# A change to a kernel

A Trainium2 kernel in raw Bass for eight cores. Each change is traced through the code before it is run; then its result is given, and at the end why.

## The inputs

From the reference program:

~~~python
D_MODEL = 1024
BATCH = 1
SEQ = 512
DEPTH = 1
N_META = 16
CHUNK = 64
PAD = CHUNK - N_META
M_HEADS = 4
R_HEADS = 4
HEAD_DIM = D_MODEL // (M_HEADS + R_HEADS)
M_WIDTH = M_HEADS * HEAD_DIM
R_WIDTH = R_HEADS * HEAD_DIM
MIX_WIDTH = M_WIDTH + R_WIDTH
PROJ_WIDTH = 4 * M_WIDTH + 4 * R_WIDTH + 2 * M_HEADS
PEER_HEADS = 8
PEER_KEYS = 128
PEER_EXPERTS = PEER_KEYS * PEER_KEYS
PEER_TOPK = 16
PEER_QDIM = 256
PEER_TOKEN_BLOCK = 256
ROPE_BASE = 10000.0
EPS = 1e-6
kernel_name = "hymba_mlstm_retnet_peer_block"
F32 = jnp.float32
_drawn_inputs = setup_inputs
def setup_inputs(seed: int = 0) -> dict:
    key = jax.random.key(seed)
    ks = jax.random.split(key, 16)
    nrm = jax.random.normal
    x = nrm(ks[0], (BATCH, SEQ, D_MODEL), F32)
    meta_tokens = nrm(ks[1], (N_META, D_MODEL), F32)
    norm1_w = 1.0 + 0.01 * nrm(ks[2], (DEPTH, D_MODEL), F32)
    w_in = nrm(ks[3], (DEPTH, D_MODEL, PROJ_WIDTH), F32) * D_MODEL ** -0.5
    i_bias = 0.1 * nrm(ks[4], (DEPTH, M_HEADS), F32)
    f_bias = jnp.linspace(3.0, 6.0, M_HEADS, dtype=F32)[None, :] + 0.01 * nrm(ks[5], (DEPTH, M_HEADS), F32)
    gate_bias = jnp.concatenate([i_bias, f_bias], axis=-1)
    m_norm_w = 1.0 + 0.01 * nrm(ks[6], (DEPTH, M_WIDTH), F32)
    r_norm_w = 1.0 + 0.01 * nrm(ks[7], (DEPTH, R_WIDTH), F32)
    w_out = nrm(ks[8], (DEPTH, MIX_WIDTH, D_MODEL), F32) * MIX_WIDTH ** -0.5
    norm2_w = 1.0 + 0.01 * nrm(ks[9], (DEPTH, D_MODEL), F32)
    peer_w_query = nrm(ks[10], (DEPTH, D_MODEL, PEER_HEADS * PEER_QDIM), F32) * D_MODEL ** -0.5
    peer_sub_keys = nrm(ks[11], (DEPTH, 2, PEER_KEYS, PEER_QDIM // 2), F32) * (PEER_QDIM // 2) ** -0.5
    peer_w_down = nrm(ks[12], (DEPTH, PEER_EXPERTS, D_MODEL), F32) * D_MODEL ** -0.5
    peer_w_up = nrm(ks[13], (DEPTH, PEER_EXPERTS, D_MODEL), F32) * PEER_HEADS ** -0.5
    final_norm_w = 1.0 + 0.01 * nrm(ks[14], (D_MODEL,), F32)
    return {"x": x, "meta_tokens": meta_tokens, "norm1_w": norm1_w, "w_in": w_in,
            "gate_bias": gate_bias, "m_norm_w": m_norm_w, "r_norm_w": r_norm_w, "w_out": w_out,
            "norm2_w": norm2_w, "peer_w_query": peer_w_query, "peer_sub_keys": peer_sub_keys,
            "peer_w_down": peer_w_down, "peer_w_up": peer_w_up, "final_norm_w": final_norm_w}
def setup_inputs(seed=0):
    import zlib
    import numpy as np
    out = dict(_drawn_inputs(seed))
    spreads = {}
    factors = {'m_norm_w': 23.843, 'r_norm_w': 41.726, 'norm2_w': 21.29, 'final_norm_w': 33.123}
    for name, (base, spread) in spreads.items():
        noise = np.random.default_rng([zlib.crc32(name.encode()), seed]).standard_normal(out[name].shape)
        drawn = base * np.exp(spread * noise) if base else spread * noise
        out[name] = __import__('jax').numpy.asarray(drawn.astype(out[name].dtype))
    for name, factor in factors.items():
        out[name] = (out[name] * factor).astype(out[name].dtype)
    return out
~~~

## The kernel

This version passes the check below. Parts that the changes do not touch are left out, as marked.

~~~python
import math
from contextlib import ExitStack
import concourse.bass as bass
from concourse import mybir
F32 = mybir.dt.float32
F32R = mybir.dt.float32r
F16 = mybir.dt.float16
BF16 = mybir.dt.bfloat16
U32 = mybir.dt.uint32
ALU = mybir.AluOpType
ACT = mybir.ActivationFunctionType
AX = mybir.AxisListType
CORES = 8
P = 128
D = 1024
KD = D // P
SEQ = 512
META = 16
PAD = 16
TOK = PAD + META + SEQ
NQ = SEQ // CORES
MH, RH = 4, 4
NH = MH + RH
HQ = MH * NQ
PH = 8
PAIRS = PH // 2
TOPK = 16
TOP8 = 8
NKEY = 128
EPS = 1e-6
# ... lines 31 to 33 left out
KT = len(ROWS)
# ... lines 35 to 41 left out
S_AT = [(7, 0), (4, 0), (4, HQ), (5, 0), (5, HQ)]
S_ORDER = [1, 2, 3, 4, 0]
KHALF = TOK // 2
NORM_OF = [KT - 1] + list(range(KT - 1))
F_ROW = 32
G_ROWS = 2 * F_ROW
G_FIRST = TOK // 2
RING = 6
# ... lines 50 to 56 stand in the diff
C_IOTA = C_MASK + 2 * NQ
# ... lines 58 to 72 stand in the diff
    with ctx:
        def sb(name, shape, dt=F32, scope=ctx):
            return scope.enter_context(nc.sbuf_tensor(name, shape, dt))
        def sem(name):
            return ctx.enter_context(nc.semaphore(name))
        def share_place(name, *groups):
            made, most = [], 0
            for group in groups:
                with ExitStack() as region:
                    made += [sb(n, shape, dt, region) for n, shape, dt in group]
                most = max(most, sum(math.prod(shape[1:]) * (2 if dt in (F16, BF16) else 4) for n, shape, dt in group))
            sb(name, [P, -(-most // 4)])
            return made
        raw = sb("raw", [P, RING, D])
        ident = sb("ident", [P, P])
        consts = sb("consts", [P, C_END])
        keys_t = sb("keys_t", [P, 2, NKEY])
        head_gain = sb("head_gain", [P, NH])
        sums = sb("sums", [P, 16])
# ... lines 92 to 100 stand in the diff
            with ExitStack() as region:
                xf = sb("xf", [P, KT, D], scope=region)
# ... lines 103 to 106 left out
            with ExitStack() as region:
                with ExitStack() as inner:
                    natural = sb("natural", [P, 2, MH, P], scope=inner)
# ... lines 110 to 116 left out
                pm_h = sb("pm_h", [P, KT, HQ], F32R, region)
                pm_l = sb("pm_l", [P, KT, HQ], F32R, region)
# ... lines 119 to 139 stand in the diff
        tv = sb("tv", [P, TOPK])
        ti = sb("ti", [P, TOPK], U32)
# ... lines 142 to 145 left out
        expd = sb("expd", [P, PAIRS, TOPK])
        den = sb("den", [P, PAIRS, 2])
# ... lines 148 to 159 stand in the diff
        qrot = sb("qrot", [P, HQ])
        tmp = sb("tmp", [P, 2, HQ])
# ... lines 162 to 164 left out
        hx = sb("hx", [P, 2, HQ])
        hsq = sb("hsq", [P, 2, HQ])
        ps = ctx.enter_context(nc.psum_tensor("ps", [P, 8, 512], F32))
        x_loaded = [sem(f"x_loaded{t}") for t in range(KT)]
        w_loaded = [sem(f"w_loaded{u}") for u in range(RING)]
# ... lines 170 to 177 stand in the diff
        wg_hi, wg_lo, g_mm, g_an, g_ln, g_u, g_fl, bc_done = (sem(n) for n in ("wg_hi", "wg_lo", "g_mm", "g_an", "g_ln", "g_u", "g_fl", "bc_done"))
        ones_ready, d_pre, d_exp, d_mask, floor_ready = (sem(n) for n in ("ones_ready", "d_pre", "d_exp", "d_mask", "floor_ready"))
        q_ready, qp_done, qp_hi, qp_lo, rot_ready = (sem(n) for n in ("q_ready", "qp_done", "qp_hi", "qp_lo", "rot_ready"))
        s_done, p_ready, p_hi, p_lo, sr_done, pr_ready, pr_hi, pr_lo = (sem(n) for n in ("s_done", "p_ready", "p_hi", "p_lo", "sr_done", "pr_ready", "pr_hi", "pr_lo"))
# ... lines 182 to 195 stand in the diff
        def norm_banks(n):
            b = 2 * (n % 2)
            return ps[:, b:b + 2, :].rearrange("p b (k c) -> p (b k) c", c=P)
        def own_twice(b):
            ks = slice(b * KD // 2, (b + 1) * KD // 2)
            return xq[:, ks, :, :], norm_banks(0)[:, ks, OWN0:OWN0 + NQ].unsqueeze(2).broadcast_to([P, KD // 2, 2, NQ])
        def tile_cols(t):
            return slice(T0[t], T0[t] + ROWS[t])
# ... lines 204 to 219 stand in the diff
            return ap[:, 2 * b:2 * b + 2, :].rearrange("p k n -> p (k n)")
        @block.sync
        def _(sp):
            def load_block(b):
                n = ring_use(b)
                if n >= RING:
# ... lines 226 to 232 stand in the diff
                sp.dma_start(raw[:, n % RING, :], w_blocks[b, :, :]).then_inc(w_loaded[n % RING], 16)
            def load_tokens(t):
                sp.dma_start(xf[0:ROWS[t], t, :], x_keys[tile_cols(t), :]).then_inc(x_loaded[t], 16)
# ... lines 236 to 261 left out
            sp.dma_start(fgain[:, :], final_gain).then_inc(res_loaded, 16)
            for b in range(B_OM + RING, B_VR + 2):
                load_block(b)
            sp.wait_ge(den_done, 1)
# ... lines 266 to 278 stand in the diff
        @block.gpsimd
        def _(pool):
# ... lines 281 to 298 left out
            nc.gpsimd.tensor_copy(xo[:, :, 1, :], xt_l[:, :, OWN].bitcast(F32)).then_inc(xo_ready, 1)
            pool.wait_ge(d_exp, 2)
            last = prob[:, KT - 1, :]
            nc.gpsimd.affine_select(out=per_head(last), in_=per_head(last), compare_op=ALU.is_ge, fill=0.0, base=OWN0,
# ... lines 303 to 315 stand in the diff
                    pool.wait_ge(routed, 2 * i + k // TOP8 + 1)
                if n >= GRING:
                    pool.wait_ge(added, n - GRING + 1)
# ... lines 319 to 322 left out
        def _(act):
            own = [0]
            def link(ins):
                own[0] += 1
                ins.then_inc(act_step, 1)
                act.wait_ge(act_step, own[0])
# ... lines 329 to 342 left out
            def once(ap):
                return ap.rearrange("p (h q) -> p h q", q=2 * NQ)[:, :, 0:NQ]
# ... lines 345 to 406 left out
            def high_weights(*js):
                for j in js:
                    b = B_OM + j
# ... lines 410 to 427 stand in the diff
                high_weights(j + 1)
                copy_rows(g, 1)
# ... lines 430 to 457 left out
            rows_and_weights(2, 12)
            act.wait_ge(folded, 3)
# ... lines 460 to 520 stand in the diff
            def expert_diagonal(i, k):
# ... lines 522 to 526 left out
                if n >= DRING:
# ... lines 528 to 537 stand in the diff
                    if 1 <= i < PAIRS - 1 and k == 2:
# ... lines 539 to 545 stand in the diff
            act.wait_ge(f_dve, 1)
            nc.scalar.dma_start(out[:, 512:D], hg[NQ:P, 0:512]).then_inc(stored, 16)
        @block.vector
        def _(dve):
            own = [0]
# ... lines 551 to 555 left out
            def link(ins):
                step(ins)
                behind()
# ... lines 559 to 646 left out
            def weigh_scores(weights, ready):
                for t in S_ORDER:
                    bank, at = S_AT[t]
                    r = ROWS[t]
                    ins = nc.vector.scalar_tensor_tensor(prob[0:r, t, :], ps[0:r, bank, at:at + HQ], SCALE, weights[0:r, t, :], ALU.mult, ALU.mult)
# ... lines 652 to 658 left out
            def low_pa(g, b):
                dve.wait_ge(pa_hi, 4 * g + b + 1)
                low, bank = bank_tiles(b, 1)
                high, _ = bank_tiles(b, 0)
                nc.vector.tensor_tensor(low, bank, high.bitcast(F32), ALU.subtract).then_inc(pa_lo, 1)
            def low_weights(j):
                dve.wait_ge(w_hi, j + 1)
                nc.vector.tensor_tensor(split_place(j)[:, 1, :], raw[:, (B_OM + j) % RING, :], split_place(j)[:, 0, :].bitcast(F32),
# ... lines 667 to 673 stand in the diff
                dve.wait_ge(mean_done, g + 1)
                nc.vector.tensor_tensor(hx[:, g, :], hx[:, g, :], ps[:, 4 + g, 0:HQ], ALU.subtract).then_inc(xc_ready, 1)
                dve.wait_ge(xc_ready, g + 1)
                scale = gains(0) if g == 0 else per_head(og[:, 1, :])
                step(nc.vector.tensor_tensor(per_head(tmp[:, g, :]), per_head(hx[:, g, :]), scale, ALU.mult))
# ... lines 679 to 691 stand in the diff
            weigh_scores(prob, p_ready)
# ... lines 693 to 731 left out
            dve.wait_ge(o_ready, 2)
# ... lines 733 to 760 stand in the diff
                par = i % 2
                first, second = slice(0, TOP8), slice(TOP8, TOPK)
# ... lines 763 to 801 left out
            def dot(i, k):
                n = gather_at(i, k)
                dve.wait_ge(gathered[n % GRING], 16 * (n // GRING + 1))
                nc.vector.scalar_tensor_tensor(rows[:, n % GRING, 0, :], rows[:, n % GRING, 0, :], 1.0, hg[:, :], ALU.mult, ALU.mult,
                                               accum_out=dots[:, i, k:k + 1]).then_inc(dotted, 1)
            def gate_mask(i):
# ... lines 808 to 810 left out
                if i >= 2:
                    dve.wait_ge(diag_ready, (i - 1) * TOPK)
# ... lines 813 to 828 stand in the diff
                    if i < PAIRS - 1 and k == (2 if i == 0 else 5):
# ... lines 830 to 835 left out
        def _(pe):
            def three(out_ap, stat, mov, first=True, last=True):
                for i, (s_, m_) in enumerate(((stat[0], mov[0]), (stat[0], mov[1]), (stat[1], mov[0]))):
                    ins = nc.tensor.matmul(out_ap, s_, m_, start=first and i == 0, stop=last and i == 2)
# ... lines 840 to 845 stand in the diff
                pe.wait_ge(w_loaded[n % RING], 16 * (n // RING + 1))
                return raw[:, n % RING, :]
# ... lines 848 to 984 left out
            def mean(g):
                pe.wait_ge(x_ready, g + 1)
                nc.tensor.matmul(ps[:, 4 + g, 0:HQ], consts[:, C_MEAN:C_MEAN + P], hx[:, g, :], start=True, stop=True).then_inc(mean_done, 1)
            def variance(g):
                pe.wait_ge(sq_ready, g + 1)
                nc.tensor.matmul(ps[:, 4 + g, HQ:2 * HQ], consts[:, C_MEAN:C_MEAN + P], hsq[:, g, :], start=True, stop=True).then_inc(var_done, 1)
# ... lines 991 to 1015 left out
                fold(1, 4, 0)
# ... lines 1017 to 1119 stand in the diff
            nc.tensor.matmul(ps[:, 7, 0:1], consts[:, C_MASK:C_MASK + 2 * NQ], sums[:, KT + 2:KT + 3], start=True, stop=True).then_inc(y_summed, 1)
def shape_constants(np):
    f32 = np.float32
    consts = np.zeros((P, C_END), f32)
    half = P // 2
# ... lines 1125 to 1129 left out
    ret = np.zeros((P, KT, RH, NQ), f32)
# ... lines 1131 to 1135 left out
    gate_consts, rope = [], []
# ... lines 1137 to 1148 left out
        rope.append(np.stack([np.cos(ang), sin], axis=1).astype(f32))
    return consts, ret.reshape(P, KT, HQ), gate_consts, rope
def kernel(x, meta_tokens, norm1_w, w_in, gate_bias, m_norm_w, r_norm_w, w_out, norm2_w,
# ... lines 1152 to 1155 left out
    def columns(w):
        w = np.asarray(w)
        n = w.shape[1] // P
        return w.reshape(KD, P, n, P).transpose(2, 1, 0, 3).reshape(n, P, D)
    def gate_rows(g):
        rows = np.zeros(g.shape[:-1] + (G_ROWS,), g.dtype)
        rows[..., :MH] = g[..., :MH]
        rows[..., F_ROW:F_ROW + MH] = g[..., MH:]
        return rows
    w_in0 = np.asarray(w_in)[0]
# ... lines 1166 to 1173 stand in the diff
        "w_gates": gate_rows(w_in0[:, 4 * (MH + RH) * P:]).reshape(KD, P, G_ROWS).transpose(1, 0, 2),
# ... lines 1175 to 1181 stand in the diff
        "consts": consts,
        "ret": ret,
# ... lines 1184 to 1188 left out
    for c in range(CORES):
        front = np.zeros((PAD + NQ * (CORES - 1 - c), D), x0.dtype)
# ... lines 1191 to 1197 stand in the diff
    out = nc.dram_tensor("out_dram", (NQ, D), F32, kind="ExternalOutput").ap()
    mixer_peer_kernel(nc, *(args["in_" + n] for n in (
# ... lines 1200 to 1203 left out
~~~

## The check

Each version is built for the chip and then run in the instruction-level simulator with its race detector on. The run must end, and the outputs must be finite and agree with the reference within bounds. A version can fail by a data race, a semaphore race, a deadlock, NaN or inf, wrong values, a read of memory that it has not written, or a refusal by the build. The simulator fills memory that was never written with NaN and refuses most reads of bytes that still belong to an earlier tile. The race detector takes semaphore waits and drains, with what follows from them, as order. Queue order serves between TensorE's matmuls and transposes, except in the row-tile case below; on another engine it does not order a compute instruction's write after an earlier compute instruction's read, whatever the distance. It also counts as data races, when nothing orders them, two engines on one PSUM bank and 32-partition quadrant, reads included; two matmuls from different row tiles of one tiling mode into one bank and quadrant; and two Pool instructions in which different Q7 cores both read or both write the same 16 partitions, the cores being counted from each operand's start partition. A wait on an engine's compute instruction covers its earlier compute instructions. Most reads of SBUF or PSUM bytes last written under another tensor's name are refused, padding included.

## Change 1, to the kernel above

~~~diff
--- before.py
+++ after.py
@@ -50,7 +50,6 @@
 B_QM, B_QR, B_KM, B_KR, B_OM, B_VM, B_OR, B_VR, B_WO = range(0, 36, 4)
 B_PQ = B_WO + NH
 B_END = B_PQ + 4 * PAIRS
-MIXED = 4
 SPLITS = 4
 C_MEAN, C_ONE = 0, P
 C_MASK = 2 * P
@@ -58,15 +57,16 @@
 C_END = C_IOTA + TOPK
 GRING = 9
 DRING = 4
+LATE = range(B_PQ - 2, B_PQ)
 FIRST = range(B_PQ, B_PQ + 4)
 FINAL = range(FIRST.stop + RING, B_END)
-FIRST_SLOT = 10
+FIRST_SLOT = 14
 def gather_at(i, k):
     return i * TOPK + k
 def blocks_used(b):
-    return b + 1 if b < B_KR else b + 1 - (FIRST.stop - B_KR)
+    return b + 1 if b < B_KR else b + 1 - (B_WO - B_KR)
 def ring_use(b):
-    return b if b < B_PQ else None if b in FIRST or b in FINAL else b - len(FIRST)
+    return b if b < LATE.start else None if b in LATE or b in FIRST or b in FINAL else b - len(LATE) - len(FIRST)
 def mixer_peer_kernel(nc, x_keys, x_own_in, w_blocks, w_gates, gate_bias, head_gains, gain1_in, gain2_in, final_gain,
                       keys_in, ident_in, consts_in, gate_consts, rope_in, ret_in, w_experts, out):
     ctx = ExitStack()
@@ -92,9 +92,9 @@
         rstd = sb("rstd", [P, 8])
         xt_h, xt_l, w_split, pq_final = share_place("xt_place", [("xt_h", [P, KD, TOK], F32R), ("xt_l", [P, KD, TOK], F32R)],
                                                     [("w_split", [P, SPLITS, 2, D], F32R)], [("pq_final", [P, len(FINAL), D], F32)])
-        wk_h, wk_l, gain2, h_res, hg, fgain = share_place(
+        wk_h, wk_l, gain2, h_res, h_gained, fgain, hg = share_place(
             "wk_place", [("wk_h", [P, 2, D], F32R), ("wk_l", [P, 2, D], F32R)],
-            [("gain2", [P, D], F32), ("h_res", [P, D], F32), ("hg", [P, D], F32), ("fgain", [P, D // 2], F32)])
+            [(n, [P, D // 2], F32) for n in ("gain2", "h_res", "h_gained", "fgain")] + [("hg", [P, D], F32)])
         with ExitStack() as mixer_rows:
             xn_h = sb("xn_h", [P, KT, D], F32R, mixer_rows)
             xn_l = sb("xn_l", [P, KT, D], F32R, mixer_rows)
@@ -119,21 +119,18 @@
         with ExitStack() as region:
             rows = sb("rows", [P, GRING, 2, D], scope=region)
         with ExitStack() as region:
-            wo_split = sb("wo_split", [P, MH, 2, D], F32R, region)
+            wo_late = sb("wo_late", [P, len(LATE), D], scope=region)
         with ExitStack() as region:
-            sb("before_split", [P, FIRST_SLOT, D], scope=region)
-            pq_split = sb("pq_split", [P, 2, len(FIRST), D], F32R, region)
-        with ExitStack() as region:
-            sb("before_first", [P, FIRST_SLOT + len(FIRST), D], scope=region)
+            sb("before_first", [P, FIRST_SLOT, D], scope=region)
             pq_first = sb("pq_first", [P, len(FIRST), D], scope=region)
         sb("row_place", [P, 2 * KT * D + max(4 * TOK + 5 * KT * HQ, (KT + 2) * D + 3 * KD * G_ROWS)])
-        (qp_h, qp_l, paT, gmask, diag, junk2, qx, sc, sc_rest, cand, cand_rest, eq, pick, query_rows) = share_place(
+        (qp_h, qp_l, paT, gmask, diag, junk2, query_rows, qx, sc, sc_rest, cand, cand_rest, eq, pick) = share_place(
             "qp_place", [("qp_h", [P, KD, HQ], F32R), ("qp_l", [P, KD, HQ], F32R)],
             [("paT", [P, KD, MH, 2, NQ], F32R)],
-            [("gmask", [P, 2, TOPK, NQ], F32), ("diag", [P, DRING, NQ], F32), ("junk2", [P, D], BF16), ("qx", [P, 2, 2 * P], F32), ("sc", [P, 2, 2, NKEY], F32),
+            [("gmask", [P, 2, TOPK, NQ], F32), ("diag", [P, DRING, NQ], F32), ("junk2", [P, D // 2], BF16),
+             ("query_rows", [P, 2, 2 * P], F32), ("qx", [P, 2, 2 * P], F32), ("sc", [P, 2, 2, NKEY], F32),
              ("sc_rest", [P, 2, NKEY], F32), ("cand", [P, TOPK, TOPK], F32), ("cand_rest", [P, TOPK * TOPK], F32),
-             ("eq", [P, 2, 2 * TOP8, TOPK], F16), ("pick", [P, 2, 2 * TOP8, TOPK], F16)],
-            [("query_rows", [P, 2, 2, P], F32)])
+             ("eq", [P, 2, 2 * TOP8, TOPK], F16), ("pick", [P, 2, 2 * TOP8, TOPK], F16)])
         topv = sb("topv", [P, 2, TOPK])
         topi = sb("topi", [P, 2, TOPK], U32)
         topf = sb("topf", [P, 2, TOPK], F16)
@@ -148,12 +145,12 @@
         dots = sb("dots", [P, PAIRS, TOPK])
         acts = sb("acts", [P, PAIRS, TOPK])
         gates = sb("gates", [P, PAIRS, TOPK])
-        ret, y_l = share_place("ret_place", [("ret", [P, KT, HQ], F32)], [("y_l", [P, NH, 2, NQ], F32R)])
-        rope, xt2 = share_place("rope_place", [("rope", [P, 2, TOK], F32)], [("xt2", [P, KD, P], F32)])
-        xq, xo, xp = share_place("xq_place", [("xq", [P, KD, 2, NQ], F32)], [("xo", [P, KD, 2, NQ], F32R)], [("xp", [P, KD, 2, NQ], F32R)])
+        ret = sb("ret", [P, KT, HQ])
+        rope, xt2 = share_place("rope_place", [("rope", [P, 2, TOK], F32)], [("xt2", [P, KD // 2, 2, NQ], F32)])
+        xq, xo = share_place("xq_place", [("xq", [P, KD, 2, NQ], F32)], [("xo", [P, KD, 2, NQ], F32R)])
         ones_r = sb("ones_r", [P, P], F32R)
         gb = sb("gb", [G_ROWS, 1])
-        gconst, y_h = share_place("gconst_place", [("gconst", [MH, TOK + MH * P], F32)], [("y_h", [P, NH, 2, NQ], F32R)])
+        gconst, y = share_place("gconst_place", [("gconst", [MH, TOK + MH * P], F32)], [("y", [P, NH, NQ], F32)])
         own_rows = sb("own_rows", [MH, 2, NQ])
         u_col = sb("u_col", [P, KT, MH])
         qT = sb("qT", [P, 2, HQ])
@@ -170,8 +167,8 @@
         gathered = [sem(f"gathered{s}") for s in range(GRING)]
         first_loaded, wg_loaded, const_loaded, table_loaded = (sem(n) for n in ("first_loaded", "wg_loaded", "const_loaded", "table_loaded"))
         res_loaded, stored = sem("res_loaded"), sem("stored")
-        pq_loaded, xo_ready, w_hi, w_lo_pool, w_lo_dve, w_spent, nat_hi, nat_ready, folded, yh_ready = (
-            sem(n) for n in ("pq_loaded", "xo_ready", "w_hi", "w_lo_pool", "w_lo_dve", "w_spent", "nat_hi", "nat_ready", "folded", "yh_ready"))
+        pq_loaded, late_loaded, xo_ready, w_hi, w_lo_pool, w_lo_dve, w_spent, nat_hi, nat_ready, folded = (
+            sem(n) for n in ("pq_loaded", "late_loaded", "xo_ready", "w_hi", "w_lo_pool", "w_lo_dve", "w_spent", "nat_hi", "nat_ready", "folded"))
         w_used, k_hi, k_lo, k_done, k_turned = (sem(n) for n in ("w_used", "k_hi", "k_lo", "k_done", "k_turned"))
         act_step, dve_step = sem("act_step"), sem("dve_step")
         nt_r, nt_xn, nt_tr, nt_hi, nt_lo, own_xn, own_tr, xq_act, xq_dve, xn_hi, xn_split = (sem(n) for n in ("nt_r", "nt_xn", "nt_tr", "nt_hi", "nt_lo", "own_xn", "own_tr", "xq_act", "xq_dve", "xn_hi", "xn_split"))
@@ -182,14 +179,14 @@
         den_done, den_read, pa_done, pa_hi, pa_lo = (sem(n) for n in ("den_done", "den_read", "pa_done", "pa_hi", "pa_lo"))
         o_ready, x_ready, mean_done, xc_ready, sq_ready, var_done, hr_ready, y_ready = (
             sem(n) for n in ("o_ready", "x_ready", "mean_done", "xc_ready", "sq_ready", "var_done", "hr_ready", "y_ready"))
-        op_done, hg_ready, h_ready, n2_tr, xt2_ready = (sem(n) for n in ("op_done", "hg_ready", "h_ready", "n2_tr", "xt2_ready"))
+        hg_ready, h_ready, n2_tr, xt2_ready = (sem(n) for n in ("hg_ready", "h_ready", "n2_tr", "xt2_ready"))
         final_loaded, y_done = sem("final_loaded"), sem("y_done")
-        pq_hi, pq_lo_pool, pq_lo_dve, xp_hi, xp_ready, q_turned = (sem(n) for n in ("pq_hi", "pq_lo_pool", "pq_lo_dve", "xp_hi", "xp_ready", "q_turned"))
+        query_read, q_turned, doubled, hg_doubled = (sem(n) for n in ("query_read", "q_turned", "doubled", "hg_doubled"))
         sc_cut, top_known, qx_ready, sc_done, sc_ready, sc_used = (sem(n) for n in ("sc_cut", "top_known", "qx_ready", "sc_done", "sc_ready", "sc_used"))
         dist_ready, exp_ready, routed, dotted, gated, diag_ready, added = (
             sem(n) for n in ("dist_ready", "exp_ready", "routed", "dotted", "gated", "diag_ready", "added"))
-        h_squared, y_squared, y_summed, f_r, f_dve = (
-            sem(n) for n in ("h_squared", "y_squared", "y_summed", "f_r", "f_dve"))
+        h_squared, h_summed, y_squared, y_summed, f_r, f_dve = (
+            sem(n) for n in ("h_squared", "h_summed", "y_squared", "y_summed", "f_r", "f_dve"))
         block = ctx.enter_context(nc.Block())
         def per_head(ap):
             return ap.rearrange("p (h q) -> p h q", q=NQ)
@@ -204,16 +201,18 @@
         def bank_tiles(b, part):
             return paT[:, 2 * b:2 * b + 2, :, part, :], ps[:, b, :].rearrange("p (k h q) -> p k h q", k=2, q=NQ)
         def split_place(j):
-            first = B_WO - B_OM
-            return wo_split[:, j - first, :, :] if first <= j < first + MH else w_split[:, j % SPLITS, :, :]
-        def row_parts(g, pair, part):
-            return ps[:, (4 if g == MIXED else 6) + pair, :].rearrange("p (h a c) -> p h a c", h=2, a=2)[:, :, part, :]
+            return w_split[:, j % SPLITS, :, :]
+        def row_parts(pair, part):
+            return ps[:, 6 + pair, :].rearrange("p (h a c) -> p h a c", h=2, a=2)[:, :, part, :]
         def row_place(g, pair):
-            return query_rows[:, pair, :, :] if g == MIXED else natural[:, g % 2, 2 * pair:2 * pair + 2, :]
-        def low_first(n):
-            return pq_split[:, 1, n, :], pq_first[:, n, :], pq_split[:, 0, n, :].bitcast(F32)
-        def transposed(half):
-            return ps[:, 2 + half, :].rearrange("p (k c q) -> p k c q", c=2, q=NQ)
+            return natural[:, g % 2, 2 * pair:2 * pair + 2, :]
+        def token_half(n):
+            return xt2[:, 2 * n:2 * n + 2, :, :].rearrange("p j a q -> p (j a q)"), ps[:, 1 + 2 * n, 0:2 * P]
+        def turned_query(i, half):
+            at = (2 + i % 2) * P
+            return ps[:, 2 + half, at:at + P]
+        def column_tile(bank, half):
+            return ps[half * NQ:(half + 1) * NQ, bank, :]
         def lo_ready(j):
             return (w_lo_dve if j % 2 else w_lo_pool), j // 2 + 1
         def two_tiles(ap, b):
@@ -226,7 +225,7 @@
                     before = n - RING
                     if B_KR <= before < B_OM:
                         sp.wait_ge(k_lo, before - B_KR + 1)
-                    elif before >= B_OM:
+                    elif B_OM <= before < B_WO:
                         sp.wait_ge(*lo_ready(before - B_OM))
                     else:
                         sp.wait_ge(w_used, blocks_used(before))
@@ -266,13 +265,16 @@
             sp.wait_ge(pr_lo, 2)
             for n, b in enumerate(FIRST):
                 sp.dma_start(pq_first[:, n, :], w_blocks[b, :, :]).then_inc(pq_loaded, 16)
-            for b in range(B_VR + 2, B_PQ):
+            for b in range(B_VR + 2, LATE.start):
                 load_block(b)
+            sp.wait_ge(pa_done, 2 * (KD // 2))
+            for n, b in enumerate(LATE):
+                sp.dma_start(wo_late[:, n, :], w_blocks[b, :, :]).then_inc(late_loaded, 16)
+            sp.wait_ge(w_spent, B_WO - B_OM)
+            for n, b in enumerate(FINAL):
+                sp.dma_start(pq_final[:, n, :], w_blocks[b, :, :]).then_inc(final_loaded, 16)
             for b in range(FIRST.stop, FINAL.start):
                 load_block(b)
-            sp.wait_ge(op_done, 2)
-            for n, b in enumerate(FINAL):
-                sp.dma_start(pq_final[:, n, :], w_blocks[b, :, :]).then_inc(final_loaded, 16)
             sp.wait_ge(f_dve, 1)
             sp.dma_start(out[:, 0:512], hg[0:NQ, 0:512]).then_inc(stored, 16)
             sp.wait_ge(stored, 32)
@@ -303,13 +305,10 @@
                                     pattern=[[0, MH], [1, NQ]], channel_multiplier=-1).then_inc(d_mask, 1)
             split_low(2)
             split_low(3)
-            for j in range(0, B_PQ - B_OM, 2):
+            for j in range(0, B_WO - B_OM, 2):
                 pool.wait_ge(w_hi, j + 1)
                 nc.gpsimd.tensor_tensor(split_place(j)[:, 1, :], raw[:, (B_OM + j) % RING, :], split_place(j)[:, 0, :].bitcast(F32),
                                         ALU.subtract).then_inc(w_lo_pool, 1)
-            for n in range(len(FIRST) // 2, len(FIRST)):
-                pool.wait_ge(pq_hi, n + 1)
-                nc.gpsimd.tensor_tensor(*low_first(n), ALU.subtract).then_inc(pq_lo_pool, 1)
             for n in range(PAIRS * TOPK):
                 i, k = divmod(n, TOPK)
                 if k % TOP8 == 0:
@@ -410,18 +409,14 @@
                     act.wait_ge(w_loaded[b % RING], 16 * (b // RING + 1))
                     if j < SPLITS:
                         act.wait_ge(k_done, RH)
-                    elif b < B_WO:
+                    else:
                         act.wait_ge(w_spent, j - SPLITS + 1)
-                    elif b < B_WO + MH:
-                        act.wait_ge(pa_done, 2 * (KD // 2))
-                    else:
-                        act.wait_ge(w_spent, j - MH - SPLITS + 1)
                     nc.scalar.copy(split_place(j)[:, 0, :], raw[:, b % RING, :]).then_inc(w_hi, 1)
             def copy_rows(g, pair):
                 act.wait_ge(w_spent, MH * g + 2 * pair + 2)
-                if 2 <= g < MIXED:
+                if g >= 2:
                     act.wait_ge(folded, g - 1)
-                nc.scalar.copy(row_place(g, pair), row_parts(g, pair, 0)).then_inc(nat_hi, 1)
+                nc.scalar.copy(row_place(g, pair), row_parts(pair, 0)).then_inc(nat_hi, 1)
             def rows_and_weights(g, j):
                 high_weights(j)
                 copy_rows(g, 0)
@@ -460,61 +455,34 @@
             nc.scalar.activation(og[:, 1, :], ps[:, 5, HQ:2 * HQ], ACT.Exp, scale=-1.0)
             nc.scalar.copy(tmp[:, 1, :], ps[:, 5, HQ:2 * HQ]).then_inc(o_ready, 1)
             high_pa(1, 3)
-            high_weights(16, 17)
             copy_rows(3, 0)
-            high_weights(18)
             copy_rows(3, 1)
-            high_weights(19, 20)
             head_square(1)
-            high_weights(21)
             head_rstd(1)
-            high_weights(22, 23)
-            for n in range(len(FIRST)):
-                act.wait_ge(pq_loaded, 16 * len(FIRST))
-                act.wait_ge(x_ready, 2)
-                nc.scalar.copy(pq_split[:, 0, n, :], pq_first[:, n, :]).then_inc(pq_hi, 1)
-            def row_rstd(n, part, src, ready, squared):
-                at = KT + 2 * n
+            def read_query(i):
+                act.wait_ge(w_used, blocks_used(B_PQ + 4 * i + 3))
+                nc.scalar.copy(query_rows[:, i % 2, :], ps[:, 4 + i % 2, 0:2 * P]).then_inc(query_read, 1)
                 for half in range(2):
-                    act.wait_ge(*ready(half))
-                    nc.scalar.activation(junk2[part, half * 512:(half + 1) * 512], src(half), ACT.Square,
-                                         accum_out=sums[part, at + half:at + half + 1]).then_inc(squared, 1)
-                    act.wait_ge(squared, half + 1)
-                    if half == 0:
-                        link(nc.scalar.activation(sums[part, at:at + 1], sums[part, at:at + 1], ACT.Identity, bias=EPS, scale=1.0 / D))
-                link(nc.scalar.activation(sums[part, at:at + 1], sums[part, at + 1:at + 2], ACT.Ln, bias=sums[part, at:at + 1], scale=1.0 / D))
-                return nc.scalar.activation(rstd[part, KT + n:KT + n + 1], sums[part, at:at + 1], ACT.Exp, scale=-0.5)
+                    act.wait_ge(q_turned, 2 * i + half + 1)
+                    nc.scalar.copy(qx[:, i % 2, half * P:(half + 1) * P], turned_query(i, half)).then_inc(qx_ready, 1)
+                for half in range(2):
+                    act.wait_ge(sc_done, 2 * i + half + 1)
+                    if i >= 2:
+                        act.wait_ge(sc_used, 2 * (i - 2) + half + 1)
+                    nc.scalar.copy(sc[:, i % 2, half, :], ps[:, 2 + half, (i % 2) * NKEY:(i % 2 + 1) * NKEY]).then_inc(sc_ready, 1)
+            act.wait_ge(n2_tr, 1)
+            nc.scalar.copy(*token_half(0)).then_inc(xt2_ready, 1)
+            act.wait_ge(hg_ready, 2)
+            nc.scalar.copy(h_res[:, :], ps[:, 0, :]).then_inc(h_ready, 1)
+            nc.scalar.activation(junk2[:, :], ps[:, 0, :], ACT.Square, accum_out=sums[:, KT:KT + 1]).then_inc(h_squared, 1)
+            read_query(0)
+            act.wait_ge(h_summed, 1)
+            link(nc.scalar.activation(sums[:, KT + 1:KT + 2], ps[:, 7, 1:2], ACT.Ln, bias=EPS, scale=1.0 / D))
+            link(nc.scalar.activation(rstd[:, KT:KT + 1], sums[:, KT + 1:KT + 2], ACT.Exp, scale=-0.5))
+            norm2 = rstd[:, KT:KT + 1]
             for half in range(2):
-                act.wait_ge(n2_tr, half + 1)
-                nc.scalar.copy(xp[:, 4 * half:4 * half + 4, 0, :], transposed(half)[:, :, 0, :]).then_inc(xp_hi, 1)
-            for half in range(2):
-                act.wait_ge(xp_ready, half + 1)
-                nc.scalar.copy(xt2[:, 4 * half:4 * half + 4, :].rearrange("p k n -> p (k n)"), ps[:, 2 + half, :]).then_inc(xt2_ready, 1)
-            def read_scores(i, half):
-                par = i % 2
-                act.wait_ge(sc_done, 2 * i + half + 1)
-                if i >= 2:
-                    act.wait_ge(sc_used, 2 * (i - 2) + half + 1)
-                nc.scalar.copy(sc[:, par, half, :], ps[:, 2 + half, par * NKEY:(par + 1) * NKEY]).then_inc(sc_ready, 1)
-            for half in range(2):
-                copy_rows(MIXED, half)
-            for half in range(2):
-                act.wait_ge(q_turned, half + 1)
-                nc.scalar.copy(qx[:, 0, half * P:(half + 1) * P], ps[:, 2 + half, 2 * P:3 * P]).then_inc(qx_ready, 1)
-                read_scores(0, half)
-            for half in range(2):
-                act.wait_ge(hg_ready, half + 1)
-                nc.scalar.copy(h_res[:, half * 512:(half + 1) * 512], ps[:, half, :]).then_inc(h_ready, 1)
-            link(row_rstd(0, slice(0, P), lambda half: h_res[:, half * 512:(half + 1) * 512], lambda half: (h_ready, half + 1), h_squared))
-            norm2 = rstd[:, KT:KT + 1]
-            def query(i):
-                par = i % 2
-                for half in range(2):
-                    act.wait_ge(w_used, blocks_used(B_PQ + 4 * i + 2 * half + 1))
-                    if i >= 2:
-                        act.wait_ge(sc_done, 2 * (i - 2) + half + 1)
-                    nc.scalar.copy(per_head(qx[:, par, half * P:(half + 1) * P]), once(ps[:, 4 + half, par * 2 * P:(par + 1) * 2 * P])).then_inc(qx_ready, 1)
-                    read_scores(i, half)
+                act.wait_ge(doubled, half + 1)
+                nc.scalar.copy(hg[:, half * 512:(half + 1) * 512], ps[:, 1 - half, :]).then_inc(hg_doubled, 1)
             def exp_gates(i):
                 act.wait_ge(dist_ready, i + 1)
                 nc.scalar.activation(expd[:, i, :], dist[:, i, :], ACT.Exp, scale=norm2, accum_out=den[:, i, 0:1]).then_inc(exp_ready, 1)
@@ -528,10 +496,10 @@
                     act.wait_ge(added, n - DRING + 1)
                 nc.scalar.mul(diag[:, n % DRING, :], gmask[:, i % 2, k, :], acts[:, i, k:k + 1]).then_inc(diag_ready, 1)
             exp_gates(0)
-            query(1)
-            query(2)
+            read_query(1)
+            read_query(2)
             exp_gates(1)
-            query(3)
+            read_query(3)
             for i in range(PAIRS):
                 for k in range(TOPK):
                     expert_diagonal(i, k)
@@ -539,7 +507,7 @@
                         exp_gates(i + 1)
             nc.scalar.preload_act_table_set("natural_log_exp_and_others")
             act.wait_ge(y_done, 1)
-            nc.scalar.activation(junk2[:, 0:512], ps[:, 6, :], ACT.Square, accum_out=sums[:, KT + 2:KT + 3]).then_inc(y_squared, 1)
+            nc.scalar.activation(junk2[:, :], ps[:, 6, :], ACT.Square, accum_out=sums[:, KT + 2:KT + 3]).then_inc(y_squared, 1)
             act.wait_ge(y_summed, 1)
             link(nc.scalar.activation(sums[:, KT + 3:KT + 4], ps[:, 7, 0:1], ACT.Ln, bias=EPS, scale=1.0 / D))
             nc.scalar.activation(rstd[:, KT + 1:KT + 2], sums[:, KT + 3:KT + 4], ACT.Exp, scale=-0.5).then_inc(f_r, 1)
@@ -667,7 +635,7 @@
                                         ALU.subtract).then_inc(w_lo_dve, 1)
             def weight_parts(g, pair):
                 dve.wait_ge(nat_hi, 2 * g + pair + 1)
-                nc.vector.tensor_tensor(row_place(g, pair), row_place(g, pair), row_parts(g, pair, 1), ALU.add).then_inc(nat_ready, 1)
+                nc.vector.tensor_tensor(row_place(g, pair), row_place(g, pair), row_parts(pair, 1), ALU.add).then_inc(nat_ready, 1)
             def gains(g):
                 return head_gain[:, g * MH:(g + 1) * MH].unsqueeze(2).broadcast_to([P, MH, NQ])
             def center(g):
@@ -679,13 +647,7 @@
             def head_outputs(g):
                 dve.wait_ge(hr_ready, g + 1)
                 behind()
-                twice, heads = [P, MH, 2, NQ], slice(g * MH, (g + 1) * MH)
-                nc.vector.tensor_tensor(y_h[:, heads, :, :], per_head(tmp[:, g, :]).unsqueeze(2).broadcast_to(twice),
-                                        per_head(hsq[:, g, :]).unsqueeze(2).broadcast_to(twice), ALU.mult).then_inc(yh_ready, 1)
-                dve.wait_ge(yh_ready, g + 1)
-                link(nc.vector.tensor_tensor(hx[:, g, :], tmp[:, g, :], hsq[:, g, :], ALU.mult))
-                nc.vector.tensor_tensor(y_l[:, heads, :, :], per_head(hx[:, g, :]).unsqueeze(2).broadcast_to(twice),
-                                        y_h[:, heads, :, :].bitcast(F32), ALU.subtract).then_inc(y_ready, 1)
+                nc.vector.tensor_tensor(y[:, g * MH:(g + 1) * MH, :], per_head(tmp[:, g, :]), per_head(hsq[:, g, :]), ALU.mult).then_inc(y_ready, 1)
             dve.wait_ge(s_done, KT)
             dve.wait_ge(d_exp, 2)
             dve.wait_ge(d_mask, 1)
@@ -733,28 +695,23 @@
             link(nc.vector.tensor_scalar(og[:, 1, :], og[:, 1, :], 1.0, None, ALU.add))
             step(nc.vector.reciprocal(og[:, 1, :], og[:, 1, :]))
             weight_parts(3, 0)
-            low_weights(17)
             weight_parts(3, 1)
             behind()
             link(nc.vector.tensor_tensor(og[:, 1, :], og[:, 1, :], tmp[:, 1, :], ALU.mult))
             step(nc.vector.tensor_tensor(per_head(og[:, 1, :]), per_head(og[:, 1, :]), gains(1), ALU.mult))
-            low_weights(19)
             dve.wait_ge(folded, 4)
             nc.vector.tensor_copy(hx[:, 1, :], ps[:, 5, 0:HQ]).then_inc(x_ready, 1)
             dve.wait_ge(x_ready, 2)
             behind()
             center(1)
-            low_weights(21)
             head_outputs(1)
-            low_weights(23)
-            for n in range(len(FIRST) // 2):
-                dve.wait_ge(pq_hi, n + 1)
-                nc.vector.tensor_tensor(*low_first(n), ALU.subtract).then_inc(pq_lo_dve, 1)
             dve.wait_ge(res_loaded, 48)
+            dve.wait_ge(w_used, blocks_used(B_PQ - 1))
             for half in range(2):
-                cols = slice(half * 512, (half + 1) * 512)
-                dve.wait_ge(op_done, half + 1)
-                nc.vector.tensor_tensor(hg[:, cols], ps[:, half, :], gain2[:, cols], ALU.mult).then_inc(hg_ready, 1)
+                cols = slice(half * 2 * P, (half + 1) * 2 * P)
+                nc.vector.tensor_tensor(h_gained[:, cols], ps[:, 0, cols], gain2[:, cols], ALU.mult).then_inc(hg_ready, 1)
+            dve.wait_ge(n2_tr, 2)
+            nc.vector.tensor_copy(*token_half(1)).then_inc(xt2_ready, 1)
             iota = consts[:, C_IOTA:C_IOTA + TOPK]
             square = [P, TOPK, TOPK]
             def route(i):
@@ -813,16 +770,10 @@
                 full = [P, TOPK, NQ]
                 nc.vector.tensor_tensor(gmask[:, i % 2, :, :], consts[:, C_MASK:C_MASK + NQ].unsqueeze(1).broadcast_to(full),
                                         gates[:, i, :].unsqueeze(2).broadcast_to(full), ALU.mult).then_inc(gated, 1)
-            for half in range(2):
-                dve.wait_ge(xp_hi, half + 1)
-                ks = slice(4 * half, 4 * half + 4)
-                nc.vector.tensor_tensor(xp[:, ks, 1, :], transposed(half)[:, :, 1, :], xp[:, ks, 0, :].bitcast(F32), ALU.subtract).then_inc(xp_ready, 1)
-            for half in range(2):
-                weight_parts(MIXED, half)
-            dve.wait_ge(hg_ready, 2)
             route(0)
             route(1)
             gate_mask(0)
+            dve.wait_ge(hg_doubled, 2)
             for i in range(PAIRS):
                 for k in range(TOPK):
                     dot(i, k)
@@ -840,6 +791,12 @@
                 return ins
             def block_of(b):
                 n = ring_use(b)
+                if b in LATE:
+                    pe.wait_ge(late_loaded, 16 * len(LATE))
+                    return wo_late[:, b - LATE.start, :]
+                if b in FIRST:
+                    pe.wait_ge(pq_loaded, 16 * len(FIRST))
+                    return pq_first[:, b - FIRST.start, :]
                 if b in FINAL:
                     pe.wait_ge(final_loaded, 16 * len(FINAL))
                     return pq_final[:, b - FINAL.start, :]
@@ -1017,103 +974,76 @@
             pe.wait_ge(pr_lo, 2)
             weighted_tokens(pr_h, pr_l, after={0: mlstm_fold, 1: lambda: mean(0), 4: lambda: variance(0), 5: retention_gates, 6: retention_fold})
             pe.wait_ge(res_loaded, 48)
-            pe.wait_ge(pa_lo, 6)
-            def residual(half):
-                nc.tensor.matmul(ps[:, half, :], ident[:, :], h_res[:, half * 512:(half + 1) * 512], start=True, stop=False)
+            pe.wait_ge(pa_lo, 5)
+            def residual(bank):
+                for half in range(2):
+                    nc.tensor.matmul(column_tile(bank, half), ident[:, half * NQ:(half + 1) * NQ], h_res[:, :], start=True, stop=False)
             residual(0)
             pe.wait_ge(nat_ready, 6)
             head_values(3)
-            residual(1)
             pe.wait_ge(o_ready, 2)
             fold(3, 5, 0)
-            def out_rows(h, y, part, half, last=False):
-                return nc.tensor.matmul(ps[:, half, :], y[:, h, :, :].rearrange("p c q -> p (c q)"),
-                                        split_place(B_WO - B_OM + h)[:, part, half * 512:(half + 1) * 512], start=False, stop=last)
+            def out_rows(h):
+                w = block_of(B_WO + h)
+                for half in range(2):
+                    ins = nc.tensor.matmul(column_tile(0, half), y[:, h, :], w[:, half * 512:(half + 1) * 512], start=False, stop=h == NH - 1)
+                ins.then_inc(w_used, 1)
+                return ins
             pe.wait_ge(y_ready, 1)
-            for h in range(MH):
-                pe.wait_ge(*lo_ready(B_WO - B_OM + h))
-                for y, part in ((y_h, 0), (y_h, 1), (y_l, 0)):
-                    for half in range(2):
-                        out_rows(h, y, part, half)
-                if h == 0:
-                    mean(1)
-                if h == 1:
-                    variance(1)
-            pe.wait_ge(yh_ready, 2)
-            for half in range(2):
-                for h in range(MH, NH):
-                    pe.wait_ge(w_hi, B_WO - B_OM + h + 1)
-                    out_rows(h, y_h, 0, half)
+            out_rows(0)
+            mean(1)
+            out_rows(1)
+            out_rows(2)
+            variance(1)
+            out_rows(3)
             pe.wait_ge(y_ready, 2)
-            for half in range(2):
-                for h in range(MH, NH):
-                    out_rows(h, y_l, 0, half)
-            for half in range(2):
-                for h in range(MH, NH):
-                    pe.wait_ge(*lo_ready(B_WO - B_OM + h))
-                    ins = out_rows(h, y_h, 1, half, h == NH - 1)
-                ins.then_inc(op_done, 1)
+            for h in range(MH, NH):
+                out_rows(h)
             for half in range(2):
                 pe.wait_ge(hg_ready, half + 1)
-                for k in range(4 * half, 4 * half + 4):
-                    ins = nc.tensor.transpose(ps[:, 2 + half, (k % 4) * P:(k % 4 + 1) * P], hg[:, k * P:(k + 1) * P], ident[:, :])
+                for j in range(2):
+                    ins = nc.tensor.transpose(ps[:, 1 + 2 * half, j * P:(j + 1) * P], h_gained[:, (2 * half + j) * P:(2 * half + j + 1) * P], ident[:, :])
                 ins.then_inc(n2_tr, 1)
-            def expert_query(i, half, second):
-                w = block_of(B_PQ + 4 * i + 2 * half + second)
-                at = (i % 2) * 2 * P + second * P
-                for k in range(KD):
-                    ins = nc.tensor.matmul(ps[:, 4 + half, at:at + P], w[:, k * P:(k + 1) * P], xt2[:, k, :], start=k == 0, stop=k == KD - 1)
-                ins.then_inc(w_used, 1)
-            def key_scores(i, half):
-                pe.wait_ge(qx_ready, 2 * i + half + 1)
-                if i >= 1:
-                    pe.wait_ge(sc_ready, 2 * i + half - 1)
-                at = (i % 2) * NKEY
-                nc.tensor.matmul(ps[:, 2 + half, at:at + NKEY], qx[:, i % 2, half * P:(half + 1) * P], keys_t[:, half, :],
-                                 start=True, stop=True).then_inc(sc_done, 1)
-            def first_query(n, half):
-                pe.wait_ge(*((pq_lo_dve, n + 1) if n < len(FIRST) // 2 else (pq_lo_pool, n + 1 - len(FIRST) // 2)))
-                pe.wait_ge(xp_ready, half + 1)
-                for k in range(half * KD // 2, (half + 1) * KD // 2):
-                    ins = nc.tensor.matmul(ps[:, 4 + n // 2, (n % 2) * 2 * P:(n % 2 + 1) * 2 * P].rearrange("p (a c) -> p a c", a=2),
-                                           xp[:, k, :, :].rearrange("p a q -> p (a q)"), pq_split[:, :, n, k * P:(k + 1) * P],
-                                           start=k == 0, stop=k == KD - 1)
-                if half == 1:
-                    ins.then_inc(w_spent, 1)
-            def turn_queries(half):
-                pe.wait_ge(nat_ready, 2 * MIXED + half + 1)
-                pe.wait_ge(xt2_ready, half + 1)
-                for second in range(2):
-                    at = 2 * P + second * NQ
-                    ins = nc.tensor.matmul(ps[:, 2 + half, at:at + NQ], query_rows[:, half, second, :], consts[:, C_MASK:C_MASK + NQ],
-                                           start=True, stop=True)
-                ins.then_inc(q_turned, 1)
-            for n, half in ((0, 0), (2, 0), (0, 1), (1, 0), (1, 1), (2, 1), (3, 0), (3, 1)):
-                first_query(n, half)
+            def expert_query(i):
+                for part in range(2):
+                    if i == 0:
+                        pe.wait_ge(xt2_ready, part + 1)
+                    w = [block_of(B_PQ + 4 * i + 2 * part + second) for second in range(2)]
+                    for k in range(KD // 2):
+                        for second in range(2):
+                            ins = nc.tensor.matmul(column_tile(4 + i % 2, second)[:, 0:2 * P], xt2[:, 2 * part + k // 2, k % 2, :],
+                                                   w[second][:, 2 * k * P:2 * (k + 1) * P], start=part == k == 0, stop=part == 1 and k == KD // 2 - 1)
+                    ins.then_inc(w_used, 2)
+            def turn_queries(i):
+                pe.wait_ge(query_read, i + 1)
+                for half in range(2):
+                    nc.tensor.transpose(turned_query(i, half), query_rows[:, i % 2, half * P:(half + 1) * P], ident[:, :]).then_inc(q_turned, 1)
+            def key_scores(i):
+                for half in range(2):
+                    pe.wait_ge(qx_ready, 2 * i + half + 1)
+                    nc.tensor.matmul(ps[:, 2 + half, (i % 2) * NKEY:(i % 2 + 1) * NKEY], qx[:, i % 2, half * P:(half + 1) * P], keys_t[:, half, :],
+                                     start=True, stop=True).then_inc(sc_done, 1)
+            expert_query(0)
             turn_queries(0)
-            key_scores(0, 0)
-            turn_queries(1)
-            key_scores(0, 1)
-            pe.wait_ge(xt2_ready, 2)
-            pe.wait_ge(nat_ready, 2 * MIXED + 2)
+            key_scores(0)
+            pe.wait_ge(h_squared, 1)
+            nc.tensor.matmul(ps[:, 7, 1:2], consts[:, C_MASK:C_MASK + 2 * NQ], sums[:, KT:KT + 1], start=True, stop=True).then_inc(h_summed, 1)
+            for half in range(2):
+                part = slice(half * NQ, (half + 1) * NQ)
+                nc.tensor.matmul(ps[:, 1 - half, :], consts[part, C_MASK:C_MASK + 2 * NQ], h_gained[part, :], start=True, stop=True).then_inc(doubled, 1)
             for i in range(1, PAIRS):
-                pe.wait_ge(qx_ready, 2 * i - 1)
-                expert_query(i, 0, 0)
-                expert_query(i, 0, 1)
-                expert_query(i, 1, 0)
-                key_scores(i, 0)
-                expert_query(i, 1, 1)
-                key_scores(i, 1)
-            pe.wait_ge(h_ready, 2)
-            def column_tile(half):
-                return ps[half * NQ:(half + 1) * NQ, 6, :]
-            for half in range(2):
-                nc.tensor.matmul(column_tile(half), ident[:, 0:NQ], h_res[:, half * 512:(half + 1) * 512], start=True, stop=False)
+                if i >= 2:
+                    pe.wait_ge(sc_ready, 2 * (i - 1))
+                expert_query(i)
+                turn_queries(i)
+                key_scores(i)
+            pe.wait_ge(h_ready, 1)
+            residual(6)
             for n in range(PAIRS * TOPK):
                 last = n == PAIRS * TOPK - 1
                 pe.wait_ge(diag_ready, n + 1)
                 for half in range(2):
-                    ins = nc.tensor.matmul(column_tile(half), diag[:, n % DRING, :], rows[:, n % GRING, 1, half * 512:(half + 1) * 512],
+                    ins = nc.tensor.matmul(column_tile(6, half), diag[:, n % DRING, :], rows[:, n % GRING, 1, half * 512:(half + 1) * 512],
                                            start=False, stop=last)
                 ins.then_inc(y_done if last else added, 1)
             pe.wait_ge(y_squared, 1)
@@ -1166,8 +1096,8 @@
     part = [w_in0[:, n * MH * P:(n + 1) * MH * P] for n in range(8)]
     mq, mk, mv, mo, rq, rk, rv, rg = (columns(w) for w in part)
     mk_turned = np.asarray(part[1]).T.reshape(MH, P, D)
-    pq = columns(np.asarray(peer_w_query)[0])
-    pq = np.stack([pq[2 * (i + second * PAIRS) + s] for i in range(PAIRS) for s in range(2) for second in range(2)])
+    pq = np.asarray(peer_w_query)[0].reshape(2, 2, 2, P, 2, PAIRS, 2 * P)
+    pq = pq.transpose(5, 1, 4, 3, 2, 0, 6).reshape(4 * PAIRS, P, D)
     consts, ret, gate_consts, rope = shape_constants(np)
     shared = {
         "w_blocks": np.concatenate([mq, rq, mk_turned, rk, mo, mv, rg, rv, np.asarray(w_out)[0].reshape(NH, P, D), pq], axis=0),
@@ -1175,7 +1105,7 @@
         "gate_bias": gate_rows(np.asarray(gate_bias)).reshape(G_ROWS, 1),
         "head_gains": np.concatenate([np.asarray(m_norm_w).reshape(MH, P), np.asarray(r_norm_w).reshape(RH, P)], axis=0).T,
         "gain1": np.broadcast_to(np.asarray(norm1_w).reshape(1, D), (P, D)),
-        "gain2": np.broadcast_to(np.asarray(norm2_w).reshape(1, D), (P, D)),
+        "gain2": np.repeat(np.asarray(norm2_w).reshape(2, D // 2), NQ, axis=0),
         "final_gain": np.repeat(np.asarray(final_norm_w).reshape(2, D // 2), NQ, axis=0),
         "keys": np.asarray(peer_sub_keys)[0].transpose(2, 0, 1),
         "ident": np.eye(P, dtype=np.float32),
@@ -1191,7 +1121,7 @@
         own = x0[NQ * c:NQ * (c + 1)]
         in_maps.append({**shared,
                         "in_x_keys": np.ascontiguousarray(np.concatenate([front, meta, x0[:NQ * (c + 1)]], axis=0)),
-                        "in_x_own": np.ascontiguousarray(np.concatenate([own, own], axis=0)),
+                        "in_x_own": np.concatenate([own[:, :D // 2], own[:, D // 2:]], axis=0),
                         "in_gate_consts": gate_consts[c], "in_rope": rope[c]})
     nc = bacc.Bacc("TRN2", target_bir_lowering=False, num_devices=1)
     args = {n: nc.dram_tensor(n, a.shape, F32, kind="ExternalInput").ap() for n, a in in_maps[0].items()}
~~~

### Trace

**Step 1. The diff in order.**
- Constants: `MIXED` goes. `LATE` = 38..39, `FIRST` = 40..43, `FINAL` = 50..55, `FIRST_SLOT` = 14. `blocks_used` and `ring_use` are redefined.
- SBUF: `gain2`, `h_res`, `h_gained`, `fgain` become [P,512] and `hg` is placed last. `wo_split` and `pq_split` give way to `wo_late`. `query_rows` joins the large group, `xt2` is [P,4,2,64], `y` is plain F32, and `xp` and `y_l` go.
- Semaphores: `late_loaded`, `query_read`, `doubled`, `hg_doubled`, `h_summed` are new.
- Helpers: `split_place`, `row_parts`, `token_half` (banks 1 and 3), `turned_query` (banks 2 and 3), `column_tile`.
- SP: ring waits, the late blocks, and the final blocks after `w_spent` 16.
- Pool: its split loop ends at j = 14.
- ACT and DVE: output-weight splits are removed. Query reads, copies of the transposes and the doubling copies are new.
- PE: residual, output projection, queries and doubling are rewritten.
- Host: `pq`, `gain2` and `x_own` are laid out again.

**Step 2. Ring arithmetic.** Do the block counts still agree? Blocks 0..11 give `w_used` 12. Block 32 gives 32+1-20 = 13, block 39 gives 20, block 43 gives 24. PE increments once per `out_rows` (8) and by 2 twice per `expert_query`: 12+8+4 = 24. Block 44 has ring use 38, so `before` = 32, and SP waits `w_used` 13. Block 49 has ring use 43 and waits for 18. Blocks 32..37 wait for `lo_ready(10..15)`. Pool's new loop still produces j = 10, 12, 14. DVE's odd ones up to 15 stand in left-out lines. The counts agree.

**Step 3. Places.** `rows` fills 18·D floats. The reserve is 10240+8704 = 18944 floats, so it fits. `pq_first` begins at 14·D, the old 10+4. `wo_late` takes 0..2·D, over `xn_h`. SP waits `pa_done` 8, every weighted-token result, before writing it. `pq_final` (6·D) overlies `w_split`, and `sp.wait_ge(w_spent, B_WO - B_OM)` asks for 16 consumed splits. The `wk_place` second group is 3072 floats against 4096. The DMAs that fill `gain2` and `h_res` are left out; their new host arrays are both (128,512).

**Step 4. Does SP stall?** It loads 32..37, then waits `pa_done` 8, then `w_spent` 16. PE reaches both before `out_rows(6)` asks for `late_loaded` 32. No cycle appears in the printed lines.

**Step 5. Residual and projection.** `residual(0)` writes bank 0, partitions 0..63 and 64..127, each with `start=True`. The Trainium skill's PSUM page gives the clear as the bank times the written quadrants, so the halves do not clear each other. `pa_lo` 5 is group 1, bank 0, the only bank written here. `out_rows(h)` has K=128, M=64, N=512 and accumulates with `start=False`. `y_ready` 1 and 2 cover heads 0..3 and 4..7.

**Step 6. Host layout of the queries.** `pq` is reshaped to (a, part, jj, P, second, pair, 256) and transposed to (pair, part, second, P, jj, a, 256). The block is 4i+2·part+second and its column group is k = 2·jj+a. PE takes `xt2[:, 2 * part + k // 2, k % 2, :]`, feature a·512+(2·part+jj)·128+p. These match.

**Step 7. Gained rows and transposes.** DVE waits `w_used` 20, multiplies bank 0 columns 0..255 (`hg_ready` 1), then 256..511 (`hg_ready` 2). PE transposes blocks 0 and 1 into bank 1 after `hg_ready` 1 and increments `n2_tr` to 1. It transposes blocks 2 and 3 into bank 3 after `hg_ready` 2, for `n2_tr` 2. Banks 0, 1 and 3 are distinct, so these overlaps touch no common bank.

**Step 8. Who announces xt2?** Two engines do.
- ACT: `act.wait_ge(n2_tr, 1)`, then `nc.scalar.copy(*token_half(0)).then_inc(xt2_ready, 1)`.
- DVE: `dve.wait_ge(n2_tr, 2)`, then `nc.vector.tensor_copy(*token_half(1)).then_inc(xt2_ready, 1)`.

PE in `expert_query(0)` runs `pe.wait_ge(xt2_ready, part + 1)`. For part 0 it waits for 1 and then reads `xt2[:, 0..1]`, which only ACT writes. For part 1 it waits for 2, the sum of both.

Is ACT's increment ordered before DVE's? DVE's copy depends on `n2_tr` 2, which PE gives after `hg_ready` 2, which is DVE's own. No link in that chain passes through ACT's copy. PE does not wait for ACT between its two transpose groups either. The overview page of the Trainium skill says the engines run in parallel and synchronise only through semaphores. If ACT is late, DVE's increment alone brings `xt2_ready` to 1, and PE reads a half not yet written.

**Step 9. Does another line close it?** Before the first matmul `block_of` waits only `pq_loaded`, a DMA count. `query_read`, `h_squared` and `doubled` come later. The old code had ACT alone increment `xt2_ready`. Elsewhere paired producers such as Pool and DVE have separate semaphores, `w_lo_pool` and `w_lo_dve`. Nothing closes the gap, so the wait for 1 can be met by either of two unordered increments.

**Step 10. Remaining PSUM places.** `turned_query` writes bank 3 after part 1 waited for both copies. The doubling matmuls take row tiles 0..63 and 64..127 but go to bank 1 and bank 0 respectively. Bank 0's readers are finished through `h_squared`, which follows ACT's `h_res` copy in one queue with a covering wait. Bank 7's sum follows DVE's last `weight_parts` through the fold. No second conflict shows.

**Step 11. Reuse in later pairs.** For i = 2, bank 4 is rewritten after `sc_ready` 2, later than `query_read` 1. `query_rows` parity 0 is rewritten by ACT after `w_used` 32, and PE's transposes of pair 0 precede that. `hg` is complete before the dots through `hg_doubled` 2. The increment of 2 on `w_used` comes from one engine in order, and waits for odd values are still met only by it. The skill's pages speak of compute increments of 1, which leaves a small legality doubt, without a stated refusal.

**Step 12. Weighing.** The fault met first should be `xt2_ready`: two engines, unordered, and a wait for 1 that needs a particular one. It is a property of the ordering, so it should be reported even where ACT's copy happens to land first. The same gap leaves PE's read of ACT's half unordered, so a data-race report is the alternative label. The semaphore race is the likelier first report.

Verdict before the run: it fails with a semaphore race (chance of passing: 7 in 100).

### Result

The version failed with a semaphore race.

~~~text
SemaphoreRace: PE (I-2684) waits for semaphore $196 xt2_ready >= 1, which can be met by Activation (I-681) (incremented it to 1) and also by DVE (I-1296) (incremented it to 2): on hardware the wait may pass after either.
~~~

## Trying a fix

Step 8 found it: PE I-2684 waits for `xt2_ready` $196 at 1, and Activation I-681 and DVE I-1296 are its two unordered producers. DVE must announce after Activation's count; one wait before DVE's copy supplies that order and keeps both waits of `expert_query(0)`.

~~~diff
--- before.py
+++ after.py
@@ -712,4 +712,5 @@
                 nc.vector.tensor_tensor(h_gained[:, cols], ps[:, 0, cols], gain2[:, cols], ALU.mult).then_inc(hg_ready, 1)
             dve.wait_ge(n2_tr, 2)
+            dve.wait_ge(xt2_ready, 1)
             nc.vector.tensor_copy(*token_half(1)).then_inc(xt2_ready, 1)
             iota = consts[:, C_IOTA:C_IOTA + TOPK]
~~~

DVE can now increment `xt2_ready` only after Activation has brought it to 1, so PE's wait for 1 always means half 0 and its wait for 2 means both. Activation's copy needs only `n2_tr` 1, which precedes `n2_tr` 2, so no cycle appears. No space or count changes. The remaining risk is a fault hidden behind this first report, most likely in the increments of `w_used` by 2 or in a left-out line. Chance of passing: 82 in 100.

The patched version passed the check.

The run confirms that the patched version passes the check; it was not run on a chip. The added wait puts DVE's increment after Activation's, so the fault is cured rather than hidden. It orders more than the data need: the copies use different banks and different halves of `xt2`, and their overlap is given up. A separate semaphore for DVE's half, with PE's part 1 waiting on it, would keep that overlap.

## Why change 1 failed

The rule comes from the message: a wait below the full total is unsafe when either of two unordered increments can meet it. PE's wait for 2 was sound, since it needs both. Before the change ACT alone incremented `xt2_ready`, so its count followed one engine's order.

A chip could be harmed (not run): the Trainium skill's overview page says engines synchronise only through semaphores, so with ACT late PE would multiply stale bytes of the shared `rope` place.

The trace in hindsight. The trace's verdict was right, for the right cause. Step 8 decided it by asking whether ACT's increment precedes DVE's; step 9 found no closing line. Step 1 is loose in saying that `fgain` becomes [P,512]: it already was `[P, D // 2]`, and `h_gained` is a new tensor; nothing rests on it. Step 4 is incomplete in "It loads 32..37": `range(B_VR + 2, LATE.start)` is 30..37, with blocks 30 and 31 waiting for `lo_ready(8)` and `lo_ready(9)`. Its conclusion stands. Step 12's alternative, PE's read of ACT's half left unordered, is the same gap, and the patched version closes it. The increment of 2 on `w_used`, doubted in step 11, stands in the patched version, so the check accepts it. Steps 2 (the base of 12 in `w_used`, the odd splits), 3 (what `pa_done` 8 covers) and 10 (bank 7 through the fold) rested partly on left-out lines.

To carry over. When a change moves one of several copies to a second engine but keeps their shared semaphore, check each wait below the full total. Every increment that the wait does not count and that could help to meet it must be ordered after the wait, or after the increments that it counts; where neither holds, add such an order or give each producer its own semaphore.
